# A change to a kernel

A Trainium2 kernel in raw Bass. Each change is traced through the code before it is run; then its result is given, and at the end why.

## The inputs

From the reference program:

~~~python
D_MODEL = 2048
BATCH = 1
SEQ = 256
DEPTH = 1
CHUNK = 64
N_MIXERS = 4
CONV_KERNEL = 31
LN_EPS = 1e-5
RWKV_HEAD_DIM = 64
RWKV_HEADS = D_MODEL // RWKV_HEAD_DIM
DECAY_LORA = 96
AAA_LORA = 96
GATE_LORA = 256
GN_EPS = 64e-5
SHORT_KERNEL = 3
FOX_HEAD_DIM = 128
FOX_HEADS = D_MODEL // FOX_HEAD_DIM
Q_BLOCK = 128
D_FF = 4 * D_MODEL
RMS_EPS = 1e-6
HEAD_DIM = 128
N_GDN_HEADS = 8
N_MOBA_HEADS = 8
GDN_WIDTH = N_GDN_HEADS * HEAD_DIM
MOBA_WIDTH = N_MOBA_HEADS * HEAD_DIM
MIX_WIDTH = GDN_WIDTH + MOBA_WIDTH
IN_PROJ_WIDTH = 4 * GDN_WIDTH + 2 * N_GDN_HEADS + 3 * MOBA_WIDTH
GDN_CONV = 4
GDN_CHUNK = 64
MOBA_BLOCK = 256
MOBA_TOPK = 3
MOBA_Q_CHUNK = 64
REL_BUCKETS = 32
REL_MAX_DIST = 128
MEM_LEN = 256
N_XATTN_HEADS = 4
XATTN_WIDTH = N_XATTN_HEADS * HEAD_DIM
D_FF_2 = 5632
FFN_CONV = 3
EPS = 1e-6
NEG = -1e30
_drawn_inputs = setup_inputs
def setup_inputs(seed=0):
    out = dict(first_inputs(seed))
    for name, value in second_inputs(seed + 1).items():
        if name != "x":
            out[name + "_2"] = value
    return out
def setup_inputs(seed=0):
    import zlib
    import numpy as np
    out = dict(_drawn_inputs(seed))
    spreads = {}
    factors = {'norm1_g': 3.925,
     'norm2_g': 2.963,
     'cc_b_in': 3.185,
     'cc_ln_g': 3.297,
     'cc_ln_b': 3.362,
     'mix_norm_g_2': 3.254,
     'gdn_norm_g_2': 8.0,
     'moba_norm_g_2': 4.376,
     'xattn_norm_g_2': 8.0,
     'mem_norm_g_2': 8.0,
     'ffn_norm_g_2': 12.363,
     'ffn_conv_b_2': 18.167,
     'final_norm_g_2': 7.895}
    for name, (base, spread) in spreads.items():
        noise = np.random.default_rng([zlib.crc32(name.encode()), seed]).standard_normal(out[name].shape)
        drawn = base * np.exp(spread * noise) if base else spread * noise
        out[name] = __import__('jax').numpy.asarray(drawn.astype(out[name].dtype))
    for name, factor in factors.items():
        out[name] = (out[name] * factor).astype(out[name].dtype)
    return out
~~~

## The kernel

This version passes the check below. Parts that the changes do not touch are left out, as marked.

~~~python
from contextlib import ExitStack
import numpy as np
import concourse.bass as bass
from concourse import mybir
F32 = mybir.dt.float32
F32R = mybir.dt.float32r
ALU = mybir.AluOpType
ACT = mybir.ActivationFunctionType
AX = mybir.AxisListType
P = 128
T = 256
TT = T // P
D = 2048
KT = D // P
COLS = 512
CT = COLS // P
PAIR = COLS // 2
PT = PAIR // P
SLOT_K = 2
DFF = 8192
MLP_CHUNK = 1024
DFF2 = 5632
CONV_K = 31
GDN_K = 4
FFN_K = 3
HD = 128
NG = 8
NM = 8
NX = 4
# ... lines 30 to 75 left out
    at, n = {}, 0
    for name, tiles in VECTORS:
        at[name] = n
        n += tiles
    for name, tiles, taps in FILTERS:
        at[name] = n
# ... lines 82 to 94 left out
    def at(self, *key):
        if self.rehearsing:
            return self.handle, self.values.get(key, 1)
        return self.handle, self.values[key]
    def last(self):
        return self.handle, self.count
# ... lines 101 to 106 left out
        before = self.holder.get(i)
        self.holder[i], self.place[key] = key, i
        return self.buffers[i], self.given.get(before, [])
    def at(self, *key):
        return self.buffers[self.place.get(key, 0)]
    def give(self, key, *signals):
        self.given[key] = [s.last() for s in signals]
class Threads:
    def __init__(self):
        self.live = []
    def start(self, work):
        self.live.append(work)
    def step(self):
        for work in list(self.live):
            if next(work, "over") == "over":
                self.live.remove(work)
    def finish(self):
        while self.live:
            self.step()
def idle(n):
    for _ in range(n):
        yield
def after(n, work):
    yield from idle(n)
    yield from work
# ... lines 132 to 136 left out
class Operand:
    def __init__(self, hi, lo, both=None):
        self.hi, self.lo, self.both = hi, lo, both
def side_by_side(both):
    return Operand(both[:, :, 0, :], both[:, :, 1, :], both)
MOBA_BLOCKS = [4, 5, 0, 2, 1, 3]
W_OUT_ORDER = [(1, 0), (1, 1), (0, 0), (0, 1), (1, 2), (0, 2), (1, 3), (0, 3)]
NORMS = ["norm1", "mem_norm", "layer_norm", "norm2", "final1", "mix_norm", "xattn_norm", "ffn_norm", "final2"]
def up_down(n):
    order = [("up", 0)]
    for c in range(1, n):
        order += [("up", c), ("down", c - 1)]
# ... lines 149 to 151 left out
def ffn_order():
    order, down = [], 0
    for c in range(N_FFN):
        order.append(("up", c))
# ... lines 156 to 160 left out
FFN_MID = 4
WIDE_K = SLOT_K * COLS // PAIR
class Kernel:
    def __init__(self, nc, stack, dram):
        self.nc, self.stack, self.dram = nc, stack, dram
        self.signals = []
        self.pe_done, self.act_done, self.dve_done, self.pool_done = (
            self.new_signal(n) for n in ("pe_done", "act_done", "dve_done", "pool_done"))
# ... lines 169 to 176 left out
        self.rings = [self.acc, self.bank, self.sq, self.tmp, self.gate, self.glu, self.ffn_pad, self.ffn_gate] = [
# ... lines 178 to 183 left out
    def sbuf(self, name, shape, dt=F32, stack=None):
        return (stack or self.stack).enter_context(self.nc.sbuf_tensor(name, shape, dt))[:]
    def psum(self, name, shape):
        return self.stack.enter_context(self.nc.psum_tensor(name, shape, F32))[:]
# ... lines 188 to 191 left out
    def buffers(self):
        self.x = self.sbuf("x_residual", [P, KT, T])
        with ExitStack() as early:
            self.normed = self.sbuf("h_plain", [P, KT, T], F32, early)
        self.h = side_by_side(self.sbuf("h_operand", [P, KT, 2, T], F32R))
        self.mem_k = self.sbuf("mem_k", [P, NX, T])
        self.mem_v = self.sbuf("mem_v", [P, TT, NX * HD])
        self.w_raw = [self.sbuf(f"w_raw{i}", [P, SLOT_K, COLS]) for i in range(RAW)]
        with ExitStack() as early:
            self.mem_in = self.sbuf("mem_in", [P, KT, T], F32, early)
        self.w_hi = [self.sbuf(f"w_hi{i}", [P, SLOT_K, COLS], F32R) for i in range(SPLIT)]
        self.w_lo = [self.sbuf(f"w_lo{i}", [P, SLOT_K, COLS], F32R) for i in range(SPLIT)]
        self.sq_buf = [self.sbuf("squares", [P, CT, T])]
        self.tmp_buf = [self.sbuf(f"scratch{i}", [P, CT, T]) for i in range(2)]
        self.square_sum = [b.rearrange("p k t -> p (k t)") for b in self.tmp_buf]
        rows = self.sbuf("rows", [P, 2, T])
        self.row = {norm: rows[:, i % 2, :] for i, norm in enumerate(NORMS)}
        self.double_gain = self.sbuf("double_gain", [P, KT])
        self.mask = self.sbuf("masks", [P, len(MASKS), P])
        self.cols = self.sbuf("feature_columns", [P, N_COLS])
        self.eps = self.sbuf("epsilons", [P, 3])
        self.acc_buf = [self.psum(f"product{i}", [P, 2 * 512]) for i in range(2)]
        self.bank_buf = [self.psum(f"small{i}", [P, 512]) for i in range(4)]
        with ExitStack() as first:
            sb = lambda name, shape, dt=F32: self.sbuf(name, shape, dt, first)
            with ExitStack() as early:
                self.mem_scaled, self.squares = (self.sbuf(n, [P, KT, T], F32, early) for n in ("mem_scaled", "first_squares"))
            with ExitStack() as early:
                self.sbuf("below_conv_hi", [P, KT, T], F32R, early)
                conv_hi = self.sbuf("conv_hi", [P, KT, T], F32R, early)
            hidden = sb("mlp_hidden", [P, KT, 2, T], F32R)
            self.u = sb("conv_out", [P, KT, T])
            self.gate_buf = [sb(f"gate{i}", [P, PT, T]) for i in range(2)]
            self.glu_buf = [sb(f"glu{i}", [P, PT, CONV_K - 1 + T]) for i in range(3)]
            self.mean, self.mem_col = sb("mean", [P, T]), sb("mem_column", [P, TT])
            self.conv_operand = Operand(conv_hi, sb("conv_lo", [P, KT, T], F32R))
        first, second = (b.rearrange("p k t -> p (k t)") for b in self.tmp_buf)
        self.hot, self.neg, self.rel = first[0:BUCKETS, 0:BIAS_W], second[0:NM, 0:BIAS_W], second[0:BUCKETS, COLS:COLS + NM]
        self.inputs = [self.sbuf(f"heads{g}", [P, 4, CT, T]) for g in range(2)]
        with ExitStack() as second:
            sb = lambda name, shape, dt=F32: self.sbuf(name, shape, dt, second)
            self.dt_bias, self.a_log = sb("dt_bias", [P, NG]), sb("a_log", [P, NG])
            self.beta, self.g, self.cum, self.grown, self.k_decay, self.beta_unit, self.beta_decay, self.half_log = (
                sb(n, [P, TT, NG]) for n in ("beta", "log_decay", "cum", "grown", "k_decay", "beta_unit", "beta_decay", "half_log"))
            self.logs, self.unit, self.o_small = (sb(n, [P, 2, TT, NG]) for n in ("logs", "unit", "o_small"))
            self.small = sb("gate_small", [P, 3, TT, NG])
            self.ba, self.token_col = sb("ba", [P, TT, 2 * NG]), sb("token_column", [P, TT])
            self.ba_rows = sb("ba_rows", [2 * NG, T])
            self.w_ba = sb("w_ba", [P, KT * 2 * NG])
            self.w_ba_hi, self.w_ba_lo = (sb(n, [P, KT * 2 * NG + P - 2 * NG], F32R) for n in ("w_ba_hi", "w_ba_lo"))
            self.work = sb("delta_work", [P, 5, TT, CT, P])
            self.state, self.ends = sb("state", [P, CT, HD]), sb("last_decay", [P, TT, 2, NG])
            self.pad = sb("conv_pad", [P, CT, GDN_K - 1 + T])
            self.v_own = sb("moba_v", [P, TT, NM * HD])
            self.moba_small, self.moba_root = sb("moba_small", [P, NM, 3, TT]), sb("moba_root", [P, NM, TT])
        self.mid = side_by_side(self.sbuf("mid_operand", [P, KT, 2, T], F32R))
        self.q_t, self.k_t, self.z = ([x[:, n] for x in self.inputs] for n in range(3))
        by_token = lambda x: x.rearrange("p k t -> p (k t)").rearrange("p (t h n) -> p t h n", t=TT, h=CT)
        self.v_beta = self.o = [by_token(x[:, 3]) for x in self.inputs]
        self.z_tok = [by_token(z) for z in self.z]
        self.mq, self.mk = self.q_t, self.k_t
        self.decay, self.a, self.a_t, self.u_t, self.qk_t = ([self.work[:, n, t] for t in range(TT)] for n in range(5))
        flat = lambda n: self.work[:, n].rearrange("p t h n -> p (t h n)")
# ... lines 255 to 258 left out
        self.bias_sb = self.work[:, 0:2].rearrange("p a t h n -> p (a t h n)").rearrange("p (h j) -> p h j", h=NM)
        self.moba_e = [flat(2), flat(3), flat(4)]
        self.cross_q, self.cross_o = self.inputs[0][:, 0], self.inputs[0][:, 1]
        self.cross_e = [self.inputs[1][:, 1 + i].rearrange("p k t -> p (k t)") for i in range(3)]
        self.cross_small = self.inputs[1][:, 0].rearrange("p k t -> p (k t)")[:, 0:NX * 3 * TT].rearrange(
            "p (h a t) -> p h a t", h=NX, a=3)
        spare = self.inputs[1].rearrange("p a k t -> p (a k t)")
        wide = FFN_K - 1 + T
        self.ffn_pad_buf = [spare[:, i * CT * wide:(i + 1) * CT * wide].rearrange("p (k t) -> p k t", k=CT) for i in range(2)]
# ... lines 268 to 274 stand in the diff
        for s in self.signals:
            s.count = 0
        for r in self.rings:
            r.n, r.holder = 0, {}
        self.pe_beside, self.act_beside, self.dve_beside, self.pool_beside = (Threads() for _ in range(4))
    def plan(self):
# ... lines 281 to 309 left out
        for kind, c in up_down(N_MLP):
            if kind == "up":
# ... lines 312 to 316 left out
        for g in range(2):
            for part in range(3):
                product(("w_in", part, g), "w_in_2", part * GW + g * COLS, 2)
        for b in MOBA_BLOCKS:
            product(("moba", b), "w_in_2", 4 * GW + 2 * NG + b * COLS, 2)
        for g in range(2):
            product(("w_in", 3, g), "w_in_2", 3 * GW + g * COLS, 2)
        for half, b in W_OUT_ORDER:
            product(("w_out", half, b), "w_out_2", b * COLS, 2, half * GW, GW)
        product(("xq",), "w_xq_2", 0, 0)
        for b in range(CT):
            product(("xo", b), "w_xo_2", b * COLS, 0, 0, NX * HD)
        for kind, c in FFN_ORDER:
            if kind == "up":
                wide(("gate", c), "w_gate_2", c * COLS, in_turn=c == 0)
                wide(("up", c), "w_up_2", c * COLS)
# ... lines 333 to 377 left out
def pe_product(k, pe, key, x, ready, tokens_out=False, k_tiles=range(KT), held=None, opening=True, closing=True,
               every=CT):
    held = held or key
    if opening:
        psum, free = k.acc.take(held)
        for f in free:
            pe.wait_ge(*f)
    psum = k.acc.at(held)
    for s, i in enumerate(k.slots[key]):
        hi, lo = k.w_hi[i % SPLIT], k.w_lo[i % SPLIT]
        pe.wait_ge(*k.lo_done(i))
        for part in range(TT if tokens_out else CT):
            for kk in range(SLOT_K):
                n_k = s * SLOT_K + kk
                kt = k_tiles[n_k]
                if part == 0 and kt % every == 0:
                    for made in ready(kt // every):
                        pe.wait_ge(*made)
                if tokens_out:
                    out, t = psum[:, part * COLS:(part + 1) * COLS], cut(part)
                    triples = [(x.hi[:, kt, t], hi[:, kk, :]), (x.lo[:, kt, t], hi[:, kk, :]), (x.hi[:, kt, t], lo[:, kk, :])]
                    opens = True
                else:
                    out, n = psum[:, part * T:(part + 1) * T], cut(part)
                    triples = [(hi[:, kk, n], x.hi[:, kt, :]), (hi[:, kk, n], x.lo[:, kt, :]), (lo[:, kk, n], x.hi[:, kt, :])]
                    opens = part % 2 == 0
                for j, (stationary, moving) in enumerate(triples):
                    first = opening and n_k == 0 and j == 0
                    final = closing and n_k == len(k_tiles) - 1 and j == 2
                    done = pe.matmul(out, stationary, moving, start=first and opens, stop=final, skip_group_check=True)
        done.then_inc(*k.pe_done.mark("used", i))
        if i == k.slots[key][-1]:
            k.pe_done.note(*key)
        k.pe_beside.step()
# ... lines 412 to 435 left out
def pe_wide_product(k, pe, key, x, ready, k_tiles=range(KT), every=CT):
    for half, s, i, last in k.order[key]:
        if s == 0:
            _, free = k.acc.take(*key, half)
            for f in free:
                pe.wait_ge(*f)
        psum = k.acc.at(*key, half)
        hi, lo = k.w_hi_wide[i % SPLIT], k.w_lo_wide[i % SPLIT]
        pe.wait_ge(*k.lo_done(i))
        for part in range(PT):
            for kk in range(WIDE_K):
                kt = k_tiles[s * WIDE_K + kk]
                if part == 0 and kt % every == 0:
                    for made in ready(kt // every):
                        pe.wait_ge(*made)
                out, n = psum[:, part * 2 * T:(part + 1) * 2 * T], cut(part)
                pe.matmul(out, hi[:, kk, n], x.both[:, kt].rearrange("p a t -> p (a t)"), start=s == 0 and kk == 0, stop=False,
                          skip_group_check=True)
                done = pe.matmul(out[:, 0:T], lo[:, kk, n], x.hi[:, kt, :], start=False, stop=last and kk == WIDE_K - 1,
                                 skip_group_check=True)
        done.then_inc(*k.pe_done.mark("used", i))
        if last:
            k.pe_done.note(*key, half)
            k.pe_done.note(*key)
        k.pe_beside.step()
def act_wide_product(k, act, key, evict=None):
    for half, s, i, last in k.order[key]:
# ... lines 463 to 467 left out
    for half, s, i, last in k.order[key]:
# ... lines 469 to 473 left out
    for half, s, i, last in k.order[key]:
# ... lines 475 to 497 left out
def act_product(k, act, key, evict=None):
    for i in k.slots[key]:
        if evict and i == k.slots[key][-1]:
            evict()
        act_hi(k, act, i + SPLIT)
        k.act_beside.step()
# ... lines 504 to 513 left out
def act_part(k, act, x, g, n, src, made, name):
    act.wait_ge(*made)
    act.activation(x.hi[:, g * CT:g * CT + n, :], src, ACT.Copy).then_inc(*k.act_done.mark("hi", name, g))
def dve_part(k, dve, x, g, n, src, name):
    hi = x.hi[:, g * CT:g * CT + n, :]
    dve.wait_ge(*k.act_done.at("hi", name, g))
    dve.tensor_tensor(x.lo[:, g * CT:g * CT + n, :], src, hi.bitcast(F32), ALU.subtract).then_inc(
        *k.dve_done.mark("lo", name, g))
# ... lines 522 to 596 left out
def dve_residual(k, dve, key, b, acc, before, bias=None):
# ... lines 598 to 613 left out
def act_prepare(k, act, norm, b, x, target_free, made, gain, half=None):
# ... lines 615 to 621 left out
def dve_prepare(k, dve, norm, b, gain, x, half=None):
    dve.wait_ge(*k.act_done.at("hi", norm, b, half))
    for n in tiles_of(b, half):
        done = dve.scalar_tensor_tensor(out=x.lo[:, n, :], in0=k.x[:, n, :], scalar=gain_column(k, gain, n),
                                        in1=x.hi[:, n, :].bitcast(F32), op0=ALU.mult, op1=ALU.subtract)
    done.then_inc(*k.dve_done.mark("lo", norm, b))
# ... lines 628 to 635 left out
def operand_ready(k, name):
    return lambda g: [k.dve_done.at("lo", name, g)]
# ... lines 638 to 678 left out
def pe_conformer(k, pe):
# ... lines 680 to 690 left out
    def bias_rows():
# ... lines 692 to 698 left out
        pe.matmul(bank[0:NM, 0:BIAS_W], k.rel, k.hot, start=True, stop=True).then_inc(*k.pe_done.mark("bias rows"))
# ... lines 700 to 741 left out
def act_conformer(k, act):
# ... lines 743 to 783 left out
    def gates(b):
        g = k.gate.at(b)
        if b == 0:
            act.wait_ge(*k.dve_done.at("gate times row"))
# ... lines 788 to 796 left out
        done.then_inc(*k.act_done.mark("gate", b))
    for b in range(D // PAIR):
# ... lines 799 to 804 left out
        if b == 6:
            act.wait_ge(*k.bias_stored.at("one row"))
            act.dma_start(d["bias_rows"][:, 1:, :], d["bias_rows"][:, 0:1, :].broadcast_to([NM, P - 1, BIAS_W])).then_inc(
# ... lines 808 to 852 left out
def act_next(k, act, norm, b, x, target_free, key, gain=None):
    if x is not None:
        act_prepare(k, act, norm, b, x, target_free, k.dve_done.at("added", *key), gain)
    k.act_beside.start(after(1, act_squares_of_x(k, act, norm, b, k.dve_done.at("added", *key))))
def dve_conformer(k, dve):
    dve.wait_ge(*k.landed["columns"].at(0))
    dve.tensor_tensor(k.double_gain, k.col("final_g", 0, KT), k.col("mix_norm_g_2", 0, KT), ALU.mult).then_inc(
# ... lines 860 to 867 left out
    def bias_rows():
        dve.wait_ge(*k.pe_done.at("bias rows"))
        dve.wait_ge(*k.landed["bias_neg"].at(0))
        dve.tensor_tensor(k.neg, k.neg, k.bank.at("bias rows")[0:NM, 0:BIAS_W], ALU.add).then_inc(*k.dve_done.mark("bias rows"))
# ... lines 872 to 893 left out
    def first_block():
        psum = k.acc.at(("cc_in", 0))
        g, _ = k.gate.take(0)
# ... lines 897 to 899 left out
        out, _ = k.glu.take(0)
# ... lines 901 to 907 left out
        dve.wait_ge(*k.act_done.at("gate", 0))
# ... lines 909 to 915 left out
    def glu(b):
        if b == 0:
            first_block()
        else:
# ... lines 920 to 923 left out
            dve.wait_ge(*k.act_done.at("gate", b))
# ... lines 925 to 992 left out
        before = [k.act_done.at("squares", "norm1", b), k.x_landed[b].at(0)]
# ... lines 994 to 998 left out
def pe_mlp(k, pe):
    for kind, c in up_down(N_MLP):
# ... lines 1001 to 1005 left out
        else:
            for b in range(CT):
                pe_wide_product(k, pe, ("w2", c, b), k.mlp_mid[c % 2], operand_ready(k, ("hidden", c)),
                                k_tiles=range(MLP_CHUNK // P), every=PT)
# ... lines 1010 to 1065 left out
        before = [k.dve_done.at("added", "w2", c - 1, b, half)] if c else [k.act_done.at("squares", "norm2", b)]
# ... lines 1067 to 1084 left out
    at = [0, width[0]]
# ... lines 1086 to 1117 left out
    at, total = [0, width[0]], sum(width)
# ... lines 1119 to 1141 left out
    at = [0, width[0]]
# ... lines 1143 to 1209 left out
def pe_gates(k, pe):
# ... lines 1211 to 1252 left out
    ends, free = k.bank.take("ends of odd chunks")
    for f in free:
        pe.wait_ge(*f)
    for odd, at in ((0, bank[:, NCH * NG:]), (1, ends)):
# ... lines 1257 to 1261 left out
def act_gates(k, act):
    n = 2 * NG
    act.wait_ge(*k.landed["w_ba"].at(0))
    act.activation(k.w_ba_hi[:, 0:KT * n], k.w_ba, ACT.Copy).then_inc(*k.act_done.mark("w_ba_hi"))
# ... lines 1266 to 1287 left out
    act.activation(k.beta, k.ba[:, :, 0:NG], ACT.Exp, scale=-1.0).then_inc(*k.act_done.mark("beta exp"))
# ... lines 1289 to 1299 left out
    for odd, src in ((0, k.bank.at("sums of g")[:, NCH * NG:]), (1, k.bank.at("ends of odd chunks"))):
        act.activation(k.ends[:, :, odd, :], src[:, 0:TT * NG].rearrange("p (t n) -> p t n", t=TT), ACT.Exp).then_inc(
# ... lines 1302 to 1307 left out
def dve_gates(k, dve):
# ... lines 1309 to 1311 left out
    dve.tensor_tensor(k.w_ba_lo[:, 0:KT * n], k.w_ba, k.w_ba_hi[:, 0:KT * n].bitcast(F32), ALU.subtract).then_inc(
# ... lines 1313 to 1318 left out
    dve.tensor_tensor(e, k.ba[:, :, NG:2 * NG], wide(k.dt_bias), ALU.add).then_inc(*k.dve_done.mark("a plus bias"))
# ... lines 1320 to 1336 left out
    dve.wait_ge(*k.act_done.at("ends"))
# ... lines 1338 to 1344 left out
def pe_delta(k, pe, g):
# ... lines 1346 to 1432 left out
    def from_state(c):
        t, r, tok = c // TT, half_of(c), slice(c * CHUNK, (c + 1) * CHUNK)
        bank = open_bank("carried", g, c)
        pe.wait_ge(*k.dve_done.at("state", g, c - 1))
# ... lines 1437 to 1478 left out
def act_delta(k, act, g):
# ... lines 1480 to 1497 left out
    act.activation(k.logs[:, 0, :, hs], logs[0], ACT.Ln, bias=k.eps[:, 2:3], scale=float(HD)).then_inc(*k.act_done.mark())
# ... lines 1499 to 1574 left out
    act.activation(root, root, ACT.Ln, bias=k.eps[:, 0:1], scale=1.0 / HD).then_inc(*k.act_done.mark())
# ... lines 1576 to 1579 left out
def dve_delta(k, dve, g):
# ... lines 1581 to 1626 left out
        a, at, u = k.a[t], k.a_t[t], k.u_t[t]
# ... lines 1628 to 1658 left out
    state = k.state
# ... lines 1660 to 1666 left out
    def grow(c):
        t, bank = c // TT, k.bank.at("grown", g, c)
        dve.wait_ge(*k.pe_done.at("grown", g, c))
        if c == 0:
            dve.tensor_copy(state, by_head(bank)).then_inc(*k.dve_done.mark("state", g, c))
        else:
# ... lines 1673 to 1676 left out
            done.then_inc(*k.dve_done.mark("state", g, c))
# ... lines 1678 to 1719 left out
def pool_delta(k, pool, g):
    yield from idle(6)
# ... lines 1722 to 1731 left out
    yield from idle(DELTA_STEPS - 16)
def pe_turn(k, pe, name, g, src, ready):
    for half in range(2):
# ... lines 1735 to 1742 left out
def act_turned(k, act, name, g, out, gain):
    for half in range(2):
        act.wait_ge(*k.pe_done.at(name, g, half))
        act.activation(out[:, half * 2:half * 2 + 2, :], k.bank.at(name, g, half).rearrange("p (h t) -> p h t", h=2), ACT.Copy,
                       scale=k.col(gain, 0)).then_inc(*k.act_done.mark(name, g))
        k.bank.give((name, g, half), k.act_done)
def pe_moba(k, pe, h):
    g, own = h // CT, slice(h * HD, (h + 1) * HD)
    q, keys = k.mq[g][:, h % CT, :], k.mk[g][:, h % CT, :]
    e, p_t = k.moba_e[h % 3][:, 0:512], k.moba_e[h % 3][:, 512:1024]
    blocks = [(0, 0, 0), (1, 0, P), (1, 1, 2 * P)]
    def open_bank(*key):
        bank, free = k.bank.take(*key)
        for f in free:
            pe.wait_ge(*f)
        return bank
    bank = open_bank("moba", "scores", h)
    pe.wait_ge(*k.dve_done.at("moba", g))
    pe.wait_ge(*k.dve_done.at("moba", 2 + g))
    for t in range(TT):
        done = pe.matmul(bank[:, t * P:t * P + (t + 1) * P], q[:, cut(t)], keys[:, 0:(t + 1) * P], start=True, stop=True)
    done.then_inc(*k.pe_done.mark("moba", "scores", h))
    yield
    yield
    yield
    bank = open_bank("moba", "turned", h)
    pe.wait_ge(*k.act_done.at("moba", "exp", h))
    for i, (t, n, at) in enumerate(blocks):
        done = pe.transpose(bank[:, cut(i)], e[:, at:at + P], k.m("identity"))
    done.then_inc(*k.pe_done.mark("moba", "turned", h))
    yield
    bank = open_bank("moba", "out", h)
    pe.wait_ge(*k.act_done.at("moba", "turned", h))
    pe.wait_ge(*k.act_done.at("moba", 4 + g))
    for i, (t, n, at) in enumerate(blocks):
        done = pe.matmul(bank[:, cut(t)], p_t[:, cut(i)], k.v_own[:, n, own], start=n == 0, stop=n == t)
    done.then_inc(*k.pe_done.mark("moba", "out", h))
    yield
def act_moba(k, act, h):
    g = h // CT
    e, p_t, small = k.moba_e[h % 3][:, 0:512], k.moba_e[h % 3][:, 512:1024], k.moba_small[:, h]
    yield
    yield
    act.wait_ge(*k.dve_done.at("moba", "maxima", h))
    for t in range(TT):
        seg = slice(t * P, t * P + (t + 1) * P)
        act.activation(e[:, seg], e[:, seg], ACT.Exp, bias=small[:, 0, t:t + 1], accum_out=small[:, 1, t:t + 1]).then_inc(
            *k.act_done.mark("moba", "exp", h))
    yield
    act.wait_ge(*k.pe_done.at("moba", "turned", h))
    act.activation(p_t[:, 0:3 * P], k.bank.at("moba", "turned", h)[:, 0:3 * P], ACT.Copy).then_inc(*k.act_done.mark("moba", "turned", h))
    k.bank.give(("moba", "turned", h), k.act_done)
    yield
    bank = k.bank.at("moba", "out", h)
    act.wait_ge(*k.pe_done.at("moba", "out", h))
    act.activation(k.mq[g][:, h % CT, :], bank[:, 0:T], ACT.Copy).then_inc(*k.act_done.mark())
    for t in range(TT):
        act.activation(e[:, cut(t)], bank[:, cut(t)], ACT.Square, accum_out=small[:, 2, t:t + 1]).then_inc(
            *k.act_done.mark("moba", "out", h))
    k.bank.give(("moba", "out", h), k.act_done)
    yield
def dve_moba(k, dve, h):
    e, small, bias = k.moba_e[h % 3][:, 0:512], k.moba_small[:, h], k.bias_sb[:, h, :]
    src = k.bank.at("moba", "scores", h)
    neg_max = small[:, 0, :]
    yield
    dve.wait_ge(*k.pe_done.at("moba", "scores", h))
    if h >= 3:
        dve.wait_ge(*k.act_done.at("moba", "out", h - 3))
    dve.wait_ge(*k.landed["bias"].at(0))
    for t in range(TT):
        seg = slice(t * P, t * P + (t + 1) * P)
        dve.scalar_tensor_tensor(out=e[:, seg], in0=src[:, seg], scalar=HD ** -0.5, in1=bias[:, (1 - t) * P:T], op0=ALU.mult,
                                 op1=ALU.add).then_inc(*k.dve_done.mark("moba", "biased", h))
    k.bank.give(("moba", "scores", h), k.dve_done)
    dve.wait_ge(*k.dve_done.last())
    for t in range(TT):
        dve.tensor_reduce(neg_max[:, t:t + 1], e[:, t * P:t * P + (t + 1) * P], AX.X, ALU.max).then_inc(*k.dve_done.mark())
    dve.wait_ge(*k.dve_done.last())
    dve.tensor_scalar(neg_max, neg_max, -1.0, None, ALU.mult).then_inc(*k.dve_done.mark("moba", "maxima", h))
    yield
    yield
    yield
    yield
def pe_moba_norm(k, pe, g):
    yield
    pe_turn(k, pe, "moba norm", g, lambda t, h: k.mq[g][:, h, cut(t)], k.dve_done.at("moba normed", g))
    yield
def act_moba_norm(k, act, g):
    root = k.moba_root[:, g * CT:(g + 1) * CT, :]
    act.wait_ge(*k.dve_done.at("moba sums", g))
    act.activation(root, root, ACT.Ln, scale=1.0 / HD).then_inc(*k.act_done.mark())
    act.wait_ge(*k.act_done.last())
# ... lines 1836 to 1841 stand in the diff
    root, total, squares = k.moba_root[:, hs, :], k.moba_small[:, hs, 1, :], k.moba_small[:, hs, 2, :]
    dve.wait_ge(*k.act_done.at("moba", "out", g * CT + CT - 1))
    dve.tensor_tensor(root, total, total, ALU.mult).then_inc(*k.dve_done.mark())
    dve.wait_ge(*k.dve_done.last())
    dve.scalar_tensor_tensor(out=root, in0=root, scalar=HD * 1e-6, in1=squares, op0=ALU.mult, op1=ALU.add).then_inc(
        *k.dve_done.mark("moba sums", g))
    dve.wait_ge(*k.act_done.at("moba roots", g))
    rows = k.mq[g].rearrange("p h (t n) -> p (h t) n", t=TT)
# ... lines 1850 to 1855 stand in the diff
    while waiting or live:
        if waiting and len(live) < depth:
            live.append(waiting.pop(0))
        live = [x for x in live if next(x, "over") != "over"]
        yield
# ... lines 1861 to 1867 stand in the diff
        for _ in work:
            steps += 1
            yield
    yield from counted(idle(DELTA_0))
    yield from counted(delta(0))
    yield from counted(delta(1))
    yield from counted(in_turn([head(h) for h in range(CT)], 3))
    yield from counted(norm(0))
# ... lines 1876 to 1882 stand in the diff
        for t in range(TT):
            bank, free = k.bank.take("v turned", g, t)
            for f in free:
                pe.wait_ge(*f)
# ... lines 1887 to 1890 left out
        yield
    def gated(g):
        yield
# ... lines 1894 to 1900 stand in the diff
            if g == 0 and part == 1:
                k.pe_beside.start(pe_gates(k, pe))
            pe_product(k, pe, ("w_in", part, g), k.h, ready)
            if part == 2:
                k.pe_beside.start(turn_v(g))
    for b in MOBA_BLOCKS:
# ... lines 1907 to 1917 stand in the diff
    def start():
        act.wait_ge(*k.pe_done.at("w2", N_MLP - 1, CT - 1))
        act.wait_ge(*k.dve_done.at("mlp over"))
        act.dma_start(k.w_ba.rearrange("p (k n) -> p k n", k=KT),
                      d["w_in_2"][:, 4 * GW:4 * GW + 2 * NG].rearrange("(k p) n -> p k n", p=P)).then_inc(*k.landed["w_ba"].mark(0))
        act.dma_start(k.dt_bias, d["dt_bias"].partition_broadcast(P)).then_inc(*k.landed["heads"].mark(0))
        act.dma_start(k.a_log, d["a_log"].partition_broadcast(P)).then_inc(*k.landed["heads"].mark(0))
        yield from act_two_norms(k, act)
# ... lines 1926 to 1939 left out
    def z_block(g):
        psum = k.acc.at(("w_in", 3, g))
        act.wait_ge(*k.pe_done.at("w_in", 3, g))
# ... lines 1943 to 1946 left out
        k.acc.give((("w_in", 3, g),), k.act_done)
    def copy_tokens(b):
        psum, half = k.acc.at(("moba", b)), k.v_own[:, :, (b - 4) * COLS:(b - 3) * COLS]
# ... lines 1950 to 1955 left out
    def delta(g):
        yield from act_delta(k, act, g)
        if g:
            act.wait_ge(*k.pe_done.at("intra", 1, 1))
            act.wait_ge(*k.dve_done.at("normed o", 1))
            act.wait_ge(*k.bias_stored.at(0))
            skew = bass.AP(d["bias_rows"].tensor, P - 1, [[BIAS_W - 1, P], [P * BIAS_W, NM], [1, T]])
            act.dma_start(k.bias_sb, skew).then_inc(*k.landed["bias"].mark(0))
# ... lines 1964 to 1972 stand in the diff
                k.act_beside.start(act_gates(k, act))
            act_product(k, act, ("w_in", part, g))
            k.act_beside.start(after(4, silu(g, part, (k.q_t, k.k_t, k.z)[part][g])))
            if part == 2:
                k.act_beside.start(after(TURN_AFTER - 1, turn_v(g)))
    for b in MOBA_BLOCKS:
# ... lines 1979 to 1998 stand in the diff
        dve.wait_ge(*k.act_done.at("hi", "mix_norm", CT - 1))
        yield from dve_two_norms(k, dve)
    def taps(g, part, out):
        for j in range(GDN_K):
            for t in range(CT):
                w = k.col("gdn_conv_w_2", (part * NG + g * CT + t) * GDN_K + j)
                tap = k.pad[:, t, j:j + T]
                if j == 0:
                    dve.wait_ge(*k.dve_done.at("padded", g, part))
                    if t == 0 and g == 0 and part == 0:
                        dve.wait_ge(*k.pool_done.at("pad zeros"))
# ... lines 2010 to 2014 left out
            if j == GDN_K - 1:
                k.dve_done.note("taps", g, part)
            yield
    def padded(g, part):
        key = ("w_in", part, g)
# ... lines 2020 to 2022 left out
        dve_times_row(k, dve, "mix_norm", k.pad[:, :, GDN_K - 1:], k.acc.at(key), "padded", g, part)
        k.acc.give((key,), k.dve_done)
        k.dve_beside.start(taps(g, part, (k.q_t, k.k_t, k.z)[part][g]))
    def copy_out(b):
        dst, g = (k.mq, k.mk)[b // 2][b % 2], b % 2
# ... lines 2028 to 2030 left out
        k.acc.give((("moba", b),), k.dve_done)
    def gated(g):
        dve.wait_ge(*k.act_done.at("z", g))
# ... lines 2034 to 2046 stand in the diff
                k.dve_beside.start(dve_gates(k, dve))
            dve_product(k, dve, ("w_in", part, g), lambda: padded(g, part))
    for b in MOBA_BLOCKS:
# ... lines 2050 to 2066 stand in the diff
    pool_wide_product(k, pool, ("w2", N_MLP - 1, CT - 1))
    pool.wait_ge(*k.pe_done.at("w2", N_MLP - 1, CT - 1))
    pool.wait_ge(*k.dve_done.at("mlp over"))
    pool.wait_ge(*k.landed["more masks"].at(0))
    pool.memset(k.pad[:, :, 0:GDN_K - 1], 0.0).then_inc(*k.pool_done.mark("pad zeros"))
    for w in (k.w_ba_hi, k.w_ba_lo):
        pool.memset(w[:, KT * 2 * NG:].bitcast(F32), 0.0).then_inc(*k.pool_done.mark("w_ba padded"))
    def sides():
        yield from idle(DELTA_0)
        yield from pool_delta(k, pool, 0)
        yield from pool_delta(k, pool, 1)
    k.pool_beside.start(sides())
    for key in k.slots:
        if key[0] in ("w_in", "moba", "w_out"):
# ... lines 2081 to 2087 stand in the diff
        e = k.cross_e[h % 3]
        return pe_head(k, pe, "cross", h, k.cross_q[:, h, :], k.mem_k[:, h, :], [k.mem_v[:, 0, own], k.mem_v[:, 1, own]],
                       e[:, 0:512], e[:, 512:1024], [k.dve_done.at("cross q"), k.act_done.at("values")], [2, 2])
# ... lines 2091 to 2097 stand in the diff
    k.act_beside.finish()
    def head(h):
        e = k.cross_e[h % 3]
        free = [k.pe_done.at("cross", "out", h - 3)] if h >= 3 else []
        return act_head(k, act, "cross", h, e[:, 0:512], e[:, 512:1024], k.cross_small[:, h], k.cross_o[:, h, :], [2, 2],
                        HD ** -0.5, False, free)
# ... lines 2104 to 2112 stand in the diff
        dve.wait_ge(*k.dve_done.at("lo", "heads_out", CT - 1))
        dve_times_row(k, dve, "xattn_norm", k.cross_q, k.acc.at(("xq",)), "cross q")
        k.acc.give((("xq",),), k.dve_done)
    k.dve_beside.start(after(3, dve_row_beside(k, dve, "xattn_norm")))
    dve_product(k, dve, ("xq",), q)
    k.dve_beside.finish()
    def head(h):
# ... lines 2120 to 2130 stand in the diff
def pe_ffn(k, pe):
    for kind, c in FFN_ORDER:
# ... lines 2133 to 2142 stand in the diff
                                k_tiles=range(len(chunks_of(c)) * CT), every=PT)
    pe_total(k, pe, "final2")
def act_ffn(k, act):
    def silu(c, half):
# ... lines 2147 to 2150 left out
    def first_gate_row(c, half):
        if half == 0:
            for ring in (k.ffn_pad, k.ffn_gate):
                _, free = ring.take(c)
# ... lines 2155 to 2158 left out
        act_first_row(k, act, k.ffn_pad.at(c)[:, half * PT:(half + 1) * PT, FFN_K - 1:], ("gate", c), half)
        k.act_beside.start(after(FFN_K + 1, silu(c, half)))
    def first_up_row(c, half):
        up, free = k.tmp.take("up", c, half)
        for f in free:
            act.wait_ge(*f)
        act_first_row(k, act, up[:, 0:PT, :], ("up", c), half)
        k.act_beside.start(hidden(c, half))
    def hidden(c, half):
        act.wait_ge(*(k.pe_done.at("ffn_down", c // 2 - FFN_MID // 2, CT - 1) if c >= FFN_MID else k.pe_done.at("xo", CT - 1)))
        g = k.ffn_gate.at(c)[:, half * PT:(half + 1) * PT, :]
        act_pair(k, act, k.ffn_mid[c % FFN_MID], half, g, k.dve_done.at("ffn hidden", c, half), ("ffn", c))
        yield
    def over(p, b, half):
        if half:
            act_next(k, act, "final2", b, None, None, ("ffn_down", p, b))
    for kind, c in FFN_ORDER:
        if kind == "up":
            if c == 0:
                k.act_beside.start(after(3, act_row_beside(k, act, "ffn_norm", "mix_norm")))
            act_wide_product(k, act, ("gate", c), lambda half: first_gate_row(c, half))
            act_wide_product(k, act, ("up", c), lambda half: first_up_row(c, half))
# ... lines 2181 to 2183 left out
    k.act_beside.finish()
    act_row(k, act, "final2", "xattn_norm")
def dve_ffn(k, dve):
    last = FFN_ORDER[-1][1]
    def taps(c, half):
        pad, g = k.ffn_pad.at(c), k.ffn_gate.at(c)
        for j in range(FFN_K):
            for t in range(half * PT, (half + 1) * PT):
                w, tap = k.col("ffn_conv_w_2", (c * CT + t) * FFN_K + j), pad[:, t, j:j + T]
# ... lines 2193 to 2205 left out
    def padded(c, half):
        out = k.ffn_pad.at(c)[:, half * PT:(half + 1) * PT, FFN_K - 1:]
        dve_second_row(k, dve, out, ("gate", c), half)
        dve.wait_ge(*k.dve_done.at("row", "ffn_norm"))
        dve.wait_ge(*k.dve_done.at("rows added", "gate", c, half))
        dve.tensor_tensor(out, out, spread_row(k.row["ffn_norm"], PT), ALU.mult).then_inc(*k.dve_done.mark("ffn padded", c, half))
        k.dve_done.note("applied", "ffn_norm")
        k.dve_beside.start(taps(c, half))
    def hidden(c, half):
        g = k.ffn_gate.at(c)[:, half * PT:(half + 1) * PT, :]
        up = k.tmp.at("up", c, half)[:, 0:PT, :]
        dve_second_row(k, dve, up, ("up", c), half)
        dve.wait_ge(*k.pool_done.at("ffn scaled", c, half))
        dve.wait_ge(*k.dve_done.at("rows added", "up", c, half))
        dve.tensor_tensor(g, g, up, ALU.mult).then_inc(*k.dve_done.mark("ffn hidden", c, half))
        k.tmp.give(("up", c, half), k.dve_done)
        k.dve_beside.start(after(1, low(c, half, g)))
    def low(c, half, g):
        dve_pair(k, dve, k.ffn_mid[c % FFN_MID], half, g, ("ffn", c))
# ... lines 2225 to 2227 left out
    def add(p, b, half):
        before = [k.dve_done.at("added", "ffn_down", p - 1, b, half)] if p else [k.act_done.at("squares", "ffn_norm", b)]
        dve_wide_residual(k, dve, ("ffn_down", p, b), b, half, before)
        if p == last and half:
            k.dve_beside.start(after(1, dve_squares_of_x(k, dve, "final2", b)))
    for kind, c in FFN_ORDER:
        if kind == "up":
            if c == 0:
                k.dve_beside.start(after(3, dve_row_beside(k, dve, "ffn_norm")))
            dve_wide_product(k, dve, ("gate", c), lambda half: padded(c, half))
            dve_wide_product(k, dve, ("up", c), lambda half: hidden(c, half))
# ... lines 2239 to 2241 left out
    k.dve_beside.finish()
# ... lines 2243 to 2247 left out
def pool_ffn(k, pool):
    pool.wait_ge(*k.dve_done.at("lo", "cross_out", 0))
    pool.wait_ge(*k.pe_done.at("cross", "out", NX - 1))
    for i in range(2):
        pool.memset(k.ffn_pad_buf[i][:, :, 0:FFN_K - 1], 0.0).then_inc(*k.pool_done.mark("ffn zeros"))
    for c in range(N_FFN):
        for half in range(2):
            g = k.ffn_gate.at(c)[:, half * PT:(half + 1) * PT, :]
            pool.wait_ge(*k.act_done.at("ffn silu", c, half))
            if c == 0:
                pool.wait_ge(*k.dve_done.at("row", "ffn_norm"))
            pool.tensor_tensor(g, g, spread_row(k.row["ffn_norm"], PT), ALU.mult).then_inc(*k.pool_done.mark("ffn scaled", c, half))
# ... lines 2260 to 2343 left out
~~~

## The check

Each version is built for the chip and then run in the instruction-level simulator with its race detector on. The run must end, and the outputs must be finite and agree with the reference within bounds. A version can fail by a data race, a semaphore race, a deadlock, NaN or inf, wrong values, a read of memory that it has not written, or a refusal by the build. The simulator fills memory that was never written with NaN and refuses most reads of bytes that still belong to an earlier tile.

## Change 1, to the kernel above

~~~diff
--- before.py
+++ after.py
@@ -268,7 +268,7 @@
         self.ffn_gate_buf = [self.inputs[0][:, 2 + i] for i in range(2)]
         ct = MLP_CHUNK // P
         self.mlp_mid = [side_by_side(hidden[:, i * ct:(i + 1) * ct]) for i in range(2)]
-        self.ffn_mid = [side_by_side(self.h.both[:, i * CT:(i + 1) * CT]) for i in range(FFN_MID)]
+        self.ffn_mid = [side_by_side(self.mid.both[:, i * CT:(i + 1) * CT]) for i in range(FFN_MID)]
         self.w_raw_wide, self.w_hi_wide, self.w_lo_wide = (
             [w.rearrange("p k n -> p (k n)").rearrange("p (k n) -> p k n", n=PAIR) for w in ws] for ws in (self.w_raw, self.w_hi, self.w_lo))
     def rewind(self):
@@ -1836,6 +1836,7 @@
     act.activation(root, root, ACT.Exp, scale=-0.5).then_inc(*k.act_done.mark("moba roots", g))
     yield
     act_turned(k, act, "moba norm", g, k.mk[g], "moba_norm_g_2")
+    act_part(k, act, k.mid, 2 + g, CT, k.mk[g], k.act_done.at("moba norm", g), "heads_out")
     yield
 def dve_moba_norm(k, dve, g):
     hs = slice(g * CT, (g + 1) * CT)
@@ -1850,6 +1851,7 @@
     factor = root.rearrange("p h t -> p (h t)").unsqueeze(2).broadcast_to([P, CT * TT, HD])
     dve.tensor_tensor(rows, rows, factor, ALU.mult).then_inc(*k.dve_done.mark("moba normed", g))
     yield
+    dve_part(k, dve, k.mid, 2 + g, CT, k.mk[g], "heads_out")
     yield
 def in_turn(heads, depth):
     waiting, live = list(heads), []
@@ -1861,7 +1863,7 @@
 DELTA_0 = 22
 DELTA_STEPS = 28
 SECOND_HEADS_AT = 97
-def side_work(delta, head, norm, gated):
+def side_work(delta, head, norm):
     steps = 0
     def counted(work):
         nonlocal steps
@@ -1876,7 +1878,6 @@
     yield from counted(idle(max(0, SECOND_HEADS_AT - steps)))
     yield from counted(in_turn([head(h) for h in range(CT, NM)], 3))
     yield from counted(norm(1))
-    yield from counted(gated(0))
 def pe_mixer(k, pe):
     def turn_v(g):
         yield from idle(TURN_AFTER - 1)
@@ -1894,7 +1895,7 @@
         pe_turn(k, pe, "gated", g, lambda t, h: k.o[g][:, t, h, :], k.dve_done.at("gated", g))
         yield
     k.pe_beside.start(after(3, pe_two_norms(k, pe)))
-    k.pe_beside.start(side_work(lambda g: pe_delta(k, pe, g), lambda h: pe_moba(k, pe, h), lambda g: pe_moba_norm(k, pe, g), gated))
+    k.pe_beside.start(side_work(lambda g: pe_delta(k, pe, g), lambda h: pe_moba(k, pe, h), lambda g: pe_moba_norm(k, pe, g)))
     ready = operand_ready(k, "mix_norm")
     for g in range(2):
         for part in range(3):
@@ -1907,11 +1908,12 @@
         pe_product(k, pe, ("moba", b), k.h, ready, tokens_out=b >= 4)
     for g in range(2):
         pe_product(k, pe, ("w_in", 3, g), k.h, ready, tokens_out=True)
-    k.pe_beside.finish()
-    k.pe_beside.start(gated(1))
+        if g:
+            k.pe_beside.finish()
+        k.pe_beside.start(gated(g))
     heads_ready = operand_ready(k, "heads_out")
     for n, (half, b) in enumerate(W_OUT_ORDER):
-        pe_product(k, pe, ("w_out", half, b), k.h, heads_ready, k_tiles=range(half * KT // 2, (half + 1) * KT // 2),
+        pe_product(k, pe, ("w_out", half, b), k.mid, heads_ready, k_tiles=range(half * KT // 2, (half + 1) * KT // 2),
                    held=("mixer", b), opening=half == 1, closing=half == 0)
 def act_mixer(k, act):
     d = k.dram
@@ -1964,9 +1966,10 @@
     def gated(g):
         yield
         act_turned(k, act, "gated", g, k.z[g], "gdn_norm_g_2")
+        act_part(k, act, k.mid, g, CT, k.z[g], k.act_done.last(), "heads_out")
         yield
     k.act_beside.start(after(3, start()))
-    k.act_beside.start(side_work(delta, lambda h: act_moba(k, act, h), lambda g: act_moba_norm(k, act, g), gated))
+    k.act_beside.start(side_work(delta, lambda h: act_moba(k, act, h), lambda g: act_moba_norm(k, act, g)))
     for g in range(2):
         for part in range(3):
             if g == 0 and part == 1:
@@ -1979,20 +1982,12 @@
         act_product(k, act, ("moba", b), (lambda: copy_tokens(b)) if b >= 4 else None)
     for g in range(2):
         act_product(k, act, ("w_in", 3, g), lambda: z_block(g))
-    k.act_beside.finish()
-    act.wait_ge(*k.pe_done.at("w_in", 3, 1))
-    for g in range(2):
-        act_part(k, act, k.h, 2 + g, CT, k.mk[g], k.act_done.at("moba norm", g), "heads_out")
-    def first_half():
-        yield
-        act_part(k, act, k.h, 0, CT, k.z[0], k.act_done.at("gated", 0), "heads_out")
-        act_turned(k, act, "gated", 1, k.z[1], "gdn_norm_g_2")
-        act_part(k, act, k.h, 1, CT, k.z[1], k.act_done.last(), "heads_out")
-        yield
-    k.act_beside.start(first_half())
+        if g:
+            k.act_beside.finish()
+        k.act_beside.start(gated(g))
     for half, b in W_OUT_ORDER:
         act_product(k, act, ("w_out", half, b),
-                    None if half else (lambda: act_next(k, act, "xattn_norm", b, k.mid, None, ("w_out", 0, b), "xattn_norm_g_2")))
+                    None if half else (lambda: act_next(k, act, "xattn_norm", b, k.h, ("w_in", 3, 1), ("w_out", 0, b), "xattn_norm_g_2")))
 def dve_mixer(k, dve):
     def start():
         dve.wait_ge(*k.pe_done.at("w2", N_MLP - 1, CT - 1))
@@ -2034,13 +2029,14 @@
         dve.tensor_tensor(k.o[g], k.o[g], k.z_tok[g], ALU.mult).then_inc(*k.dve_done.mark("gated", g))
         yield
         yield
+        dve_part(k, dve, k.mid, g, CT, k.z[g], "heads_out")
+        yield
     def add(b):
         dve_residual(k, dve, ("w_out", 0, b), b, ("mixer", b), [k.dve_done.at("group", "final1", b)])
-        dve_prepare(k, dve, "xattn_norm", b, "xattn_norm_g_2", k.mid)
+        dve_prepare(k, dve, "xattn_norm", b, "xattn_norm_g_2", k.h)
         k.dve_beside.start(after(1, dve_squares_of_x(k, dve, "xattn_norm", b)))
     k.dve_beside.start(after(3, start()))
-    k.dve_beside.start(side_work(lambda g: dve_delta(k, dve, g), lambda h: dve_moba(k, dve, h), lambda g: dve_moba_norm(k, dve, g),
-                                 gated))
+    k.dve_beside.start(side_work(lambda g: dve_delta(k, dve, g), lambda h: dve_moba(k, dve, h), lambda g: dve_moba_norm(k, dve, g)))
     for g in range(2):
         for part in range(3):
             if g == 0 and part == 1:
@@ -2050,17 +2046,9 @@
         dve_product(k, dve, ("moba", b), (lambda: copy_out(b)) if b < 4 else None)
     for g in range(2):
         dve_product(k, dve, ("w_in", 3, g))
-    k.dve_beside.finish()
-    for _ in gated(1):
-        pass
-    for g in range(2):
-        dve_part(k, dve, k.h, 2 + g, CT, k.mk[g], "heads_out")
-    def first_half():
-        yield
-        dve_part(k, dve, k.h, 0, CT, k.z[0], "heads_out")
-        dve_part(k, dve, k.h, 1, CT, k.z[1], "heads_out")
-        yield
-    k.dve_beside.start(first_half())
+        if g:
+            k.dve_beside.finish()
+        k.dve_beside.start(gated(g))
     for half, b in W_OUT_ORDER:
         dve_product(k, dve, ("w_out", half, b), None if half else (lambda: add(b)))
 def pool_mixer(k, pool):
@@ -2081,7 +2069,7 @@
             pool_product(k, pool, key)
 def pe_cross(k, pe):
     k.pe_beside.start(after(3, pe_total_beside(k, pe, "xattn_norm")))
-    pe_product(k, pe, ("xq",), k.mid, operand_ready(k, "xattn_norm"))
+    pe_product(k, pe, ("xq",), k.h, operand_ready(k, "xattn_norm"))
     k.pe_beside.finish()
     def head(h):
         own = slice(h * HD, (h + 1) * HD)
@@ -2091,7 +2079,7 @@
     for _ in in_turn([head(h) for h in range(NX)], 3):
         pass
     for b in range(CT):
-        pe_product(k, pe, ("xo", b), k.h, operand_ready(k, "cross_out"), k_tiles=range(NX))
+        pe_product(k, pe, ("xo", b), k.mid, operand_ready(k, "cross_out"), k_tiles=range(NX))
 def act_cross(k, act):
     k.act_beside.start(after(3, act_row_beside(k, act, "xattn_norm", "final1")))
     act_product(k, act, ("xq",))
@@ -2104,9 +2092,9 @@
     for _ in in_turn([head(h) for h in range(NX)], 3):
         pass
     act.wait_ge(*k.pe_done.at("w_out", 0, CT - 1))
-    act_part(k, act, k.h, 0, NX, k.cross_o, k.act_done.last(), "cross_out")
+    act_part(k, act, k.mid, 0, NX, k.cross_o, k.act_done.last(), "cross_out")
     for b in range(CT):
-        act_product(k, act, ("xo", b), lambda: act_next(k, act, "ffn_norm", b, k.mid, ("xq",), ("xo", b), "ffn_norm_g_2"))
+        act_product(k, act, ("xo", b), lambda: act_next(k, act, "ffn_norm", b, k.h, ("xq",), ("xo", b), "ffn_norm_g_2"))
 def dve_cross(k, dve):
     def q():
         dve.wait_ge(*k.pe_done.at("xq"))
@@ -2120,11 +2108,11 @@
         return dve_head(k, dve, "cross", h, k.cross_e[h % 3][:, 0:512], k.cross_small[:, h], [2, 2], HD ** -0.5, None, [])
     for _ in in_turn([head(h) for h in range(NX)], 3):
         pass
-    dve_part(k, dve, k.h, 0, NX, k.cross_o, "cross_out")
+    dve_part(k, dve, k.mid, 0, NX, k.cross_o, "cross_out")
     def add(b):
         before = [k.act_done.at("squares", "xattn_norm", b)]
         dve_residual(k, dve, ("xo", b), b, ("xo", b), before)
-        dve_prepare(k, dve, "ffn_norm", b, "ffn_norm_g_2", k.mid)
+        dve_prepare(k, dve, "ffn_norm", b, "ffn_norm_g_2", k.h)
         k.dve_beside.start(after(1, dve_squares_of_x(k, dve, "ffn_norm", b)))
     for b in range(CT):
         dve_product(k, dve, ("xo", b), lambda: add(b))
@@ -2133,10 +2121,10 @@
         if kind == "up":
             if c == 0:
                 k.pe_beside.start(after(3, pe_total_beside(k, pe, "ffn_norm")))
-            pe_wide_product(k, pe, ("gate", c), k.mid, operand_ready(k, "ffn_norm"))
-            pe_wide_product(k, pe, ("up", c), k.mid, operand_ready(k, "ffn_norm"))
+            pe_wide_product(k, pe, ("gate", c), k.h, operand_ready(k, "ffn_norm"))
+            pe_wide_product(k, pe, ("up", c), k.h, operand_ready(k, "ffn_norm"))
         else:
-            hidden = side_by_side(k.h.both[:, (2 * c % FFN_MID) * CT:(2 * c % FFN_MID + 2) * CT])
+            hidden = side_by_side(k.mid.both[:, (2 * c % FFN_MID) * CT:(2 * c % FFN_MID + 2) * CT])
             for b in range(CT):
                 pe_wide_product(k, pe, ("ffn_down", c, b), hidden,
                                 lambda n: [k.dve_done.at("lo", ("ffn", 2 * c + n // 2), n % 2)],
~~~

### Trace

1. Hunks in order.
- `ffn_mid` becomes a view of `self.mid` in place of `self.h`.
- `act_moba_norm` and `dve_moba_norm` gain `act_part`/`dve_part` into `k.mid`, group 2+g, name "heads_out".
- `side_work` loses its `gated` argument and the call `gated(0)`.
- `pe_mixer`: `gated(g)` starts after each `("w_in", 3, g)` product, with `finish()` before the second; w_out reads `k.mid`.
- `act_mixer`: `gated` gains an `act_part` into mid group g. The block with `act.wait_ge(*k.pe_done.at("w_in", 3, 1))` goes. xattn_norm is prepared into `k.h` under the key ("w_in", 3, 1).
- `dve_mixer`: matching `dve_part`; the old `first_half` goes.
- Cross: xq reads `k.h`, xo reads `k.mid`, cross_out goes to `k.mid`, ffn_norm to `k.h`.
- FFN: gate/up read `k.h`, ffn_down reads `k.mid`.

2. Where is `mid`? `self.mid = side_by_side(self.sbuf("mid_operand", ...))` stands after `with ExitStack() as second:` has closed, so its tensor takes the addresses that the `second` tensors gave back. The same device puts `h_operand` over `h_plain`. Offsets per partition from that start, up to small padding:
- dt_bias and a_log: 64 B.
- Eight [TT, NG] tensors of 64 B: to 576.
- logs, unit, o_small, 128 B each: to 960.
- small 192: to 1152. ba 128: to 1280. token_col 8: to 1288.
- ba_rows 1024: to 2312. w_ba 1024: to 3336.
- w_ba_hi and w_ba_lo, 368 x 4 = 1472 each: to 6280.
- work, 5 x 4096 = 20480: 6280 to 26760.
- state 2048: to 28808. ends 128: to 28936. pad 4144: to 33080. v_own follows.

`mid` is 16 x 2 x 256 x 4 = 32768 B, bytes 0 to 32768. A group of four k-tiles is 8192 B: group 0 is 0 to 8192, group 1 to 16384, group 2 to 24576, group 3 to 32768.

3. The users of `work` at that stage. `bias_sb` is `work[:, 0:2]`, 6280 to 14472. `moba_e = [flat(2), flat(3), flat(4)]` is 14472 to 18568, 18568 to 22664 and 22664 to 26760. Each slot has e in its first 2048 B and p_t in the next. Group 2 of mid, 16384 to 24576, therefore lies across all three `moba_e` slots. Padding of some tens of bytes does not alter this.

4. Is group 2 written before the slots are finished with? `side_work` runs `counted(in_turn([head(h) for h in range(CT)], 3))`, `counted(norm(0))`, an idle to step 97, and then `in_turn([head(h) for h in range(CT, NM)], 3)`. The new `act_part(k, act, k.mid, 2 + g, ...)` and `dve_part` stand in norm(0), so they write mid group 2 before heads 4 to 7 run.
- Head 4: `k.moba_e[4 % 3]`, slot 1. DVE writes e at 18568 to 20616, ACT writes Exp there, p_t from 20616, then Square into e.
- Head 5: slot 2, e at 22664 to 24712, inside group 2 up to 24576.
- Head 6: slot 0, e to 16520, p_t 16520 to 18056 (three blocks of 128 floats).
- Head 7: slot 1 again.

Concretely, k-tile 8 has hi at 16384 to 17408 and lo at 17408 to 18432. Head 6's p_t overwrites most of both. K-tile 9 hi at 18432 to 19456 loses most of its bytes to e of heads 4 and 7.

5. Is group 2 produced again before its use? After the change "heads_out" for group 2 is written only in `act_moba_norm`/`dve_moba_norm` with g=0. norm(1) writes group 3, gated(0) group 0, gated(1) group 1. The removed lines `act_part(k, act, k.h, 2 + g, ...)` after `finish()` were the late writers, and they targeted `h`. So the bytes stay overwritten. W_OUT_ORDER begins with (1, 0), where `k_tiles=range(8, 16)` reads group 2 of `k.mid`, waiting `k.dve_done.at("lo", "heads_out", 2)`, a count long passed. Every half-1 product, b 0 to 3, multiplies softmax weights and leftovers in place of the normed MoBA heads 0 to 3.

6. Is this also a data race? ACT's hi write comes before DVE's `dve_part`, which waits `act_done.at("hi", ...)`; DVE's write of e for head 4 follows that wait in its own queue. ACT's Exp waits "maxima" of the same head, later on DVE than the lo write. PE's read in w_out follows `pe_moba_norm(1)`, which waits "moba normed" 1; DVE reached that through "moba out" 7 from ACT. For the early side, ACT's hi write follows "moba sums" 0 and PE's "out" 3, so heads 0 to 3 have been read. The pairs between engines are ordered; DVE's lo write and later e write are ordered by DVE's wait on PE's scores of head 4, which wait DVE's `("moba", 3)`, made after the lo write. The damage is ordered overwriting.

7. Does gated(0) hit live data? It starts after `("w_in", 3, 0)`, about step 104 at eight slots a product (6 x 8 + 6 x 8 + 8), with heads 4 to 7 possibly live. Group 0, 0 to 8192, covers the gate tensors and bias heads 0 and 1 (6280 to 8328). Delta ends at step 22 + 58 = 80, and heads 0 and 1 are past. Heads 4 to 7 read bias from 10376 up. Closed for the printed lines; the delta bodies are left out.

8. gated(1) and norm(1): group 1 takes bias heads 2 to 7 and part of slot 0, after `finish()`, so head 7 is done on ACT, which waited "maxima" and PE's "out". Group 3 covers the slot 2 tail, which head 5 uses before norm(1), and state, ends and pad, whose uses came before heads 4 to 7. Closed.

9. `k.h` for xattn_norm: prepared under ("w_in", 3, 1), the last product to read the mix_norm operand. ffn_norm into h is keyed on ("xq",). cross_out into mid waits `("w_out", 0, CT - 1)`. `hidden` in act_ffn waits ("xo", CT - 1) for c below 4, the last reader of cross_out. These hold.

10. Could waits cycle? PE's gated(0) waits DVE's gated(0), which waits ACT's z 0, which waits PE's finished `("w_in", 3, 0)`. That product is issued earlier, so no cycle appears. Operands are F32R tiles of the same shapes as before, legal for the same engines.

11. Would the overwritten data be finite? Exp of non-positive arguments, copied transposes, squares and normed heads are finite. The bytes have been written, so NaN is not expected. A refusal for bytes belonging to another tensor is conceivable, since `delta_work` wrote them last, but these buffers share storage by design and each byte was written. The overwrite is certain on every schedule, and the w_out sums for half the contraction lose group 2, which reaches the residual. The forecast is wrong values, with a refused read as the next possibility.

Verdict before the run: it gives wrong values (chance of passing: 4 in 100).

### Result

The version read memory that it had not written, or went out of bounds.

~~~text
RuntimeError: Attempt to read data for sbuf tensor mid_operand (id: 75) accessed memory that's potentially conflicting with
  - delta_work (line 185, 
~~~

## Trying a fix

Steps 4 and 5 found it: `mid_operand` (id 75) is read where `delta_work` (line 185, message cut there) wrote last. Group 2 needs writing in norm(1). Likely same slip: `gated(0)` writes group 0 over `token_col` before `z_block(1)`; group 0 moves into gated(1).

~~~diff
--- before.py
+++ after.py
@@ -1837,5 +1837,7 @@
     yield
     act_turned(k, act, "moba norm", g, k.mk[g], "moba_norm_g_2")
-    act_part(k, act, k.mid, 2 + g, CT, k.mk[g], k.act_done.at("moba norm", g), "heads_out")
+    if g:
+        for n in range(2):
+            act_part(k, act, k.mid, 2 + n, CT, k.mk[n], k.act_done.at("moba norm", n), "heads_out")
     yield
 def dve_moba_norm(k, dve, g):
@@ -1852,5 +1854,7 @@
     dve.tensor_tensor(rows, rows, factor, ALU.mult).then_inc(*k.dve_done.mark("moba normed", g))
     yield
-    dve_part(k, dve, k.mid, 2 + g, CT, k.mk[g], "heads_out")
+    if g:
+        for n in range(2):
+            dve_part(k, dve, k.mid, 2 + n, CT, k.mk[n], "heads_out")
     yield
 def in_turn(heads, depth):
@@ -1967,5 +1971,7 @@
         yield
         act_turned(k, act, "gated", g, k.z[g], "gdn_norm_g_2")
-        act_part(k, act, k.mid, g, CT, k.z[g], k.act_done.last(), "heads_out")
+        if g:
+            for n in range(2):
+                act_part(k, act, k.mid, n, CT, k.z[n], k.act_done.last(), "heads_out")
         yield
     k.act_beside.start(after(3, start()))
@@ -2030,5 +2036,7 @@
         yield
         yield
-        dve_part(k, dve, k.mid, g, CT, k.z[g], "heads_out")
+        if g:
+            for n in range(2):
+                dve_part(k, dve, k.mid, n, CT, k.z[n], "heads_out")
         yield
     def add(b):
~~~

In norm(1) all eight heads have finished with `moba_e`, and `mk[0]` still holds its normed heads, so group 2 stays intact until w_out. Groups 0 and 1 are written after `finish()`, past `z_block(1)`, and PE needs them only from product (0, 0). No wait is reversed and no buffer added. The remaining risk is a left-out reader of the tensors under `mid`, or a race that the refusal hid. Passing is more likely than not. Chance of passing: 77 in 100.

The patched version passed the check.

The run confirms that writing groups 2 and 0 later removes the refused read; group 3 is still written in norm(1) and group 1 in gated(1). The patched version was not run on a chip. It cures the overwriting, and gives up the early writes of groups 2 and 0 that the change wanted. The `token_col` part was a guess at the left-out lines of `z_block`, and the run did not test it alone. Placing `mid` clear of the tensors still live would be another mend if SBUF has the room.

## Why change 1 failed

The check's own text gives the rule that most reads of bytes that still belong to an earlier tile are refused. The code and the message together show that a later write through a view of `k.work` gives them back to that tensor. The kernel before the change was safe because the heads went into `k.h` after `k.act_beside.finish()`, and `k.mid` was first written for xattn_norm. On a chip, by the code, w_out would multiply softmax data as normed heads (not run).

The trace in hindsight. Steps 2 to 5 found the cause; step 11 forecast the wrong kind of failure. It called a refusal merely "conceivable" and set it aside because the "buffers share storage by design and each byte was written". For most reads a written byte does not satisfy the checker when its last write came through another tensor, so the run stopped at a read, before any value was compared.

Smaller slips: step 4 ends `e` at its 2048-byte view. The segments 0 to 128 and 128 to 384 fill 1536 bytes, so head 6's `e` ends at 16008 and only its `p_t` reaches k-tile 8. Steps 7 and 8 part groups 0 and 1 at the end of bias head 1 (8328); group 0 ends at byte 8192, in the tail of head 1. Step 7 also closed group 0 without asking whether `z_block(1)`, whose lines are partly left out, still reads `token_col`. The patched version makes that question idle.

To carry over. When an operand moves to a buffer that reuses earlier tensors' storage and its writes move earlier, lay out both in bytes and list later writes and reads through the old tensors' views. In this simulator such an overwrite is, for most reads, a refused read before it is a wrong value.
